# A change to a kernel

A Trainium2 kernel in Tile for eight cores. Each change is traced through the code before it is run; then its result is given, and at the end why.

## The inputs

From the reference program:

~~~python
D_MODEL = 2048
BATCH = 1
SEQ = 256
DEPTH = 1
N_HEADS = 16
HEAD_DIM = 128
D_LIN = N_HEADS * HEAD_DIM
CONV_QKV = 4
CHUNK = 64
POOL_WINDOWS = (2, 4, 8, 16)
N_POOL_GROUPS = len(POOL_WINDOWS)
D_POOL = D_MODEL
POOL_GROUP_DIM = D_POOL // N_POOL_GROUPS
D_FF = 5632
CONV_FFN = 3
EPS = 1e-6
D_IN_PROJ = 4 * D_LIN + 2 * N_HEADS + D_POOL + 2 * D_MODEL
kernel_name = "hybrid_gdn_pool_convglu_trunk"
_drawn_inputs = setup_float32
def setup_float32(seed: int = 0) -> dict:
    key = jax.random.key(0)
    ks = jax.random.split(key, 20)
    f32 = jnp.float32
    def nrm(k, shape, scale):
        return jax.random.normal(k, shape, f32) * scale
    def gain(k, shape):
        return 1.0 + 0.02 * jax.random.normal(k, shape, f32)
    x = jax.random.normal(ks[0], (BATCH, SEQ, D_MODEL), f32)
    a_init = jax.random.uniform(ks[4], (DEPTH, N_HEADS), f32, 1.0, 16.0)
    dt = jnp.exp(jax.random.uniform(ks[5], (DEPTH, N_HEADS), f32, np.log(1e-3), np.log(1e-1)))
    dt_bias = dt + jnp.log(-jnp.expm1(-dt))
    return {
        "x": x,
        "norm_mix_w": gain(ks[1], (DEPTH, D_MODEL)),
        "w_in": nrm(ks[2], (DEPTH, D_MODEL, D_IN_PROJ), D_MODEL ** -0.5),
        "conv_qkv_w": nrm(ks[3], (DEPTH, CONV_QKV, 3 * D_LIN), CONV_QKV ** -0.5),
        "a_log": jnp.log(a_init),
        "dt_bias": dt_bias,
        "gdn_norm_w": gain(ks[6], (DEPTH, HEAD_DIM)),
        "pool_w": nrm(ks[7], (DEPTH, N_POOL_GROUPS, POOL_GROUP_DIM, POOL_GROUP_DIM), POOL_GROUP_DIM ** -0.5),
        "pool_scale": gain(ks[8], (DEPTH, D_POOL)),
        "w_out": nrm(ks[9], (DEPTH, D_MODEL, D_MODEL), D_MODEL ** -0.5),
        "norm_ffn_w": gain(ks[10], (DEPTH, D_MODEL)),
        "w_up": nrm(ks[11], (DEPTH, D_MODEL, 2 * D_FF), D_MODEL ** -0.5),
        "conv_ffn_w": nrm(ks[12], (DEPTH, CONV_FFN, D_FF), CONV_FFN ** -0.5),
        "conv_ffn_b": nrm(ks[13], (DEPTH, D_FF), 0.02),
        "w_down": nrm(ks[14], (DEPTH, D_FF, D_MODEL), D_FF ** -0.5),
        "norm_final_w": gain(ks[15], (D_MODEL,)),
    }
def setup_float32(seed=0):
    import zlib
    import numpy as np
    out = dict(_drawn_inputs(seed))
    spreads = {}
    factors = {'norm_mix_w': 3.73,
     'gdn_norm_w': 26.761,
     'pool_scale': 22.147,
     'norm_ffn_w': 15.191,
     'conv_ffn_b': 21.378,
     'norm_final_w': 7.545}
    for name, (base, spread) in spreads.items():
        noise = np.random.default_rng([zlib.crc32(name.encode()), seed]).standard_normal(out[name].shape)
        drawn = base * np.exp(spread * noise) if base else spread * noise
        out[name] = __import__('jax').numpy.asarray(drawn.astype(out[name].dtype))
    for name, factor in factors.items():
        out[name] = (out[name] * factor).astype(out[name].dtype)
    return out
def setup_inputs():
    return {k: jnp.asarray(v).astype(jnp.bfloat16) for k, v in setup_float32(0).items()}
~~~

## The kernel

This version passes the check below. Parts that the changes do not touch are left out, as marked.

~~~python
import numpy as np
import ml_dtypes
import concourse.bass as bass
from concourse import mybir
AL = mybir.AluOpType
AF = mybir.ActivationFunctionType
BF = mybir.dt.bfloat16
F32 = mybir.dt.float32
I32 = mybir.dt.int32
EPS = 1e-6
G8 = [list(range(8))]
AX8 = ("core_a", "core_b", "hbm")
NL = (1, 2, 4, 8, 16, 32, 64)
def input_shard_spec():
    return {
        "a_log": (None, AX8),
        "dt_bias": (None, AX8),
        "pool_w": (None, ("core_a", "core_b"), None, "hbm"),
        "pool_scale": (None, AX8),
        "w_out": (None, None, AX8),
        "norm_ffn_w": (None, AX8),
        "conv_ffn_w": (None, None, AX8),
# ... lines 23 to 29 left out
    def negmask(s):
        bi, bj = i[:, None] // s, i[None, :] // s
        return -((bi % 2 == 1) & (bj == bi - 1)).astype(np.float32)
# ... lines 33 to 48 left out
def kernel(tc, ins, outs):
    nc = tc.nc
    V, S, P, T, SY = nc.vector, nc.scalar, nc.gpsimd, nc.tensor, nc.sync
    id_np, cb_np, pm_np = _tables()
    id_d = nc.inline_tensor(id_np, "idtab")
    cb_d = nc.inline_tensor(cb_np, "cbtab")
    pm_d = nc.inline_tensor(pm_np, "pmtab")
    x = ins["x"][0]
    w_in = ins["w_in"][0]
    w_up = ins["w_up"][0]
    with (
        tc.sbuf_pool(name="wt", bufs=1) as wp,
        tc.sbuf_pool(name="sb", bufs=1) as sb,
        tc.psum_pool(name="ps", bufs=1) as pp,
    ):
        def pj(shape, dt=F32, name="pj"):
            return pp.tile(shape, dt, name=name, tag="pj", bufs=3)
        def ch(shape, dt=F32, name="ch"):
            return pp.tile(shape, dt, name=name, tag="ch", bufs=3)
        def gd(shape, dt=F32, name="gd"):
            return pp.tile(shape, dt, name=name, tag="gd", bufs=2)
        xt = [sb.tile([128, 2048], BF, name=f"xt{b}", tag="b4", bufs=7) for b in range(2)]
        idt = sb.tile([128, 384], BF, name="idt")
        ident, triu, ones = idt[:, 0:128], idt[:, 128:256], idt[:, 256:384]
        triuE = idt[:, 128:384]
        nwr = sb.tile([16, 128], BF, name="nwr")
        rows = sb.tile([5, 128], BF, name="rows")
        adt = sb.tile([128, 4], BF, name="adt")
        cwr = sb.tile([4, 3, 256], BF, name="cwr", tag="rw")
        SY.dma_start(out=idt[:], in_=id_d[:, :])
        S.dma_start(out=nwr[:], in_=ins["norm_mix_w"][0].rearrange("(k p) -> k p", p=128))
        for b in range(2):
            for hh, q in ((0, SY), (1, S)):
                q.dma_start(out=xt[b][:, hh * 1024:(hh + 1) * 1024], in_=x[b * 128:(b + 1) * 128, hh * 1024:(hh + 1) * 1024])
        S.preload_act_table_set("natural_log_exp_and_others")
        zt = sb.tile([128, 128], BF, name="zt")
        V.memset(zt[:], 0.0)
        warm = pp.tile([128, 128], F32, name="warm", tag="gd", bufs=2)
        for i in range(32):
            T.matmul(warm[:], lhsT=zt[:], rhs=zt[:], start=True, stop=True)
        pid = SY.partition_id()
        pid_p = P.partition_id()
        def arena(name, n, tag):
            return wp.tile([128, n], BF, name=name, tag=tag)
        def view(t, off, c, k=16):
            return t[:, off:off + k * c].rearrange("p (k c) -> p k c", c=c)
        arA = arena("arA", 12288, "A")
        arB = arena("arB", 4096, "B")
        arC = arena("arC", 16384, "C")
        arG = arena("arG", 12288, "G")
        arE = arena("arE", 8192, "E")
        arK = arena("arK", 3976, "K")
        nmt = arK[:, 3080:3976].rearrange("p (l c) -> p l c", l=7)
        WINDOW = 4
        flight = []
        def bulk(out, in_):
            d = SY.dma_start(out=out, in_=in_)
            if len(flight) >= WINDOW:
                tc.add_manual_dep(d.ins, flight[-WINDOW].ins.name, mybir.DependencyInfo(mybir.DependencyClass.Sync, mybir.DependencyReason.DATA), reason="window")
            flight.append(d)
        def wload(t, src, off, width, pieces, dma=None):
            n = 16 // pieces
            for i in range(pieces):
                (dma or SY.dma_start)(
                    out=t[:, i * n:(i + 1) * n, 0:width],
                    in_=src[i * n * 128:(i + 1) * n * 128, off].rearrange("(k p) c -> p k c", p=128),
                )
        def wseg(t, slot, off, pieces=4):
            v = view(t, slot * 4096, 256)
            wload(v, w_in, bass.ds(off, 256), 256, pieces)
            return v
        cb = arK[:, 512:640]
        SY.dma_start(out=cb, in_=cb_d[:, :])
        wk = wseg(arA, 0, pid * 256 + 2048)
        SY.dma_start(out=cwr[:], in_=ins["conv_qkv_w"][0].rearrange("t (s r) -> t s r", s=3)[:, :, bass.ds(pid * 256, 256)])
        wba = view(arK, 0, 32)
        SY.dma_start(out=wba, in_=w_in[:, 8192:8224].rearrange("(k p) c -> p k c", p=128))
        SY.dma_start(out=adt[:, 0:2], in_=ins["a_log"][0:1, :].to_broadcast([128, 2]))
        SY.dma_start(out=adt[:, 2:4], in_=ins["dt_bias"][0:1, :].to_broadcast([128, 2]))
        wpp = wseg(arA, 1, pid * 256 + 8224)
        pmt = arK[:, 640:1026]
        SY.dma_start(out=pmt, in_=pm_d[bass.ds(pid, 1), :, :].rearrange("o p c -> (o p) c"))
        wq = wseg(arA, 2, pid * 256)
        wv = wseg(arB, 0, pid * 256 + 4096)
        SY.dma_start(out=rows[0:2, :], in_=ins["norm_ffn_w"][0].rearrange("(k p) -> k p", p=128))
        SY.dma_start(out=rows[2:4, :], in_=ins["pool_scale"][0].rearrange("(k p) -> k p", p=128))
        SY.dma_start(out=rows[4:5, :], in_=ins["gdn_norm_w"][:, :])
        plw = view(arK, 1544, 256, 4)
        SY.dma_start(out=plw, in_=ins["pool_w"][0, 0].rearrange("(k p) c -> p k c", p=128))
        wz = wseg(arC, 0, pid * 256 + 6144)
        wga = wseg(arC, 1, pid * 256 + 10272)
        wgb = wseg(arC, 2, pid * 256 + 12320)
        xo = view(arK, 2568, 256, 2)
        fwr = sb.tile([4, 704], BF, name="fwr", tag="rw")
        SY.dma_start(out=fwr[0:3, :], in_=ins["conv_ffn_w"][0])
        SY.dma_start(out=fwr[3:4, :], in_=ins["conv_ffn_b"][:, :])
        fnw = sb.tile([128, 256], BF, name="fnw")
        SY.dma_start(out=fnw[:], in_=ins["norm_final_w"][:].rearrange("(o f) -> o f", o=1).to_broadcast([128, 256]))
        wo = view(arC, 12288, 256)
        wload(wo, ins["w_out"][0], slice(0, 256), 256, 4)
        wg = view(arG, 0, 768)
        wload(wg, w_up, bass.ds(pid * 704, 704), 704, 16, dma=bulk)
        late = {}
        def load_up():
            t = arena("aru", 12288, "A")
            late["u"] = view(t, 0, 704)
            wload(late["u"], w_up, bass.ds(pid * 704 + 5632, 704), 704, 16, dma=bulk)
        def load_down():
# ... lines 157 to 160 left out
            P.tensor_copy(out=late["d"][0][0:1, 0:5:4, 0:1], in_=xall[0][0:1, 0:2, 0:1])
            wd = ins["w_down"][0]
            for i in range(6):
                d = late["d"][i]
                if i < 5:
                    for h in range(2):
                        bulk(d[:, h * 4:h * 4 + 4], wd.rearrange("(r q) c -> q r c", q=704)[i * 128:(i + 1) * 128, h * 4:h * 4 + 4])
                else:
                    for h in range(2):
                        bulk(d[h * 64:(h + 1) * 64], wd.rearrange("(j h q) c -> h q j c", h=2, q=704)[h, 640:704])
        lev = cb[:, 0:128]
        mhalf = sb.tile([128, 1], F32, name="mhalf")
        V.memset(mhalf[:], -0.5)
        onef = sb.tile([8, 1], F32, name="onef")
        V.memset(onef[:], 1.0)
        onec = sb.tile([128, 1], BF, name="onec")
        V.memset(onec[:], 1.0)
        raw = sb.tile([128, 3, 2, 259], BF, name="raw")
        V.memset(raw[:, :, :, 0:3], 0.0)
        gp = sb.tile([128, 6, 258], BF, name="gp")
        V.memset(gp[:, :, 0:2], 0.0)
        def rsqrt(src, n, name):
            a = sb.tile([128, n], I32, name=f"ri_{name}")
            y = sb.tile([128, n], F32, name=f"ry_{name}")
            xh = sb.tile([128, n], F32, name=f"rx_{name}")
            t = sb.tile([128, n], F32, name=f"rt_{name}")
            V.tensor_scalar(out=a[:], in0=src.bitcast(I32), scalar1=1, scalar2=None, op0=AL.logical_shift_right)
            V.tensor_scalar(out=y[:].bitcast(I32), in0=a[:], scalar1=-1, scalar2=0x5F3759DF, op0=AL.mult, op1=AL.add)
            V.tensor_scalar(out=xh[:], in0=src, scalar1=-0.5, scalar2=None, op0=AL.mult)
            for i in range(3):
                V.tensor_tensor(out=t[:], in0=y[:], in1=y[:], op=AL.mult)
                V.tensor_tensor(out=t[:], in0=t[:], in1=xh[:], op=AL.mult)
                V.scalar_tensor_tensor(out=y[:], in0=t[:], scalar=1.5, in1=y[:], op0=AL.add, op1=AL.mult)
            return y
        def rpow(src, n, name):
            y = sb.tile([128, n], F32, name=f"rp_{name}")
            P.tensor_tensor(out=y[:], in0=src, in1=mhalf[:].to_broadcast([128, n]), op=AL.pow)
            return y
        def hilo(src, n, name):
            hl = sb.tile([128, 2, n], BF, name=f"hl_{name}")
            V.tensor_copy(out=hl[:, 0], in_=src)
            V.tensor_tensor(out=hl[:, 1], in0=src, in1=hl[:, 0], op=AL.subtract)
            return hl
        pv = gd([128, 16], BF, name="pv")
        T.transpose(out=pv[:], in_=nwr[:, :], identity=ident[0:16, 0:16])
        nw = sb.tile([128, 16], F32, name="nw")
        V.tensor_copy(out=nw[:], in_=pv[:])
        hT = sb.tile([128, 16, 256], BF, name="hT")
        ss0 = sb.tile([128, 3], F32, name="ss0")
        jx = sb.tile([128, 2048], BF, name="jx", tag="b4", bufs=7)
        ms = sb.tile([128, 2], F32, name="ms0")
        with tc.manual_schedule(engines={mybir.EngineType.Activation, mybir.EngineType.DVE}):
            pid_v = V.partition_id()
            for b in range(2):
                if b == 0:
                    S.activation(out=jx[:], in_=xt[b][:], func=AF.Square, accum_out=ss0[:, b:b + 1])
                bs = slice(b * 128, (b + 1) * 128)
                for g in range(2):
                    pt = (ch if b == 1 and g == 1 else pj)([128, 8, 128], BF, name="pt")
                    for k in range(8):
                        T.transpose(out=pt[:, k, :], in_=xt[b][:, (g * 8 + k) * 128:(g * 8 + k + 1) * 128], identity=ident)
                    if b == 0 or g == 0:
                        V.tensor_tensor(out=hT[:, g * 8:g * 8 + 8, bs], in0=pt[:], in1=nw[:, g * 8:g * 8 + 8].unsqueeze(2).to_broadcast([128, 8, 128]), op=AL.mult)
                    else:
                        for k in range(8):
                            S.activation(out=hT[:, 8 + k, bs], in_=pt[:, k, :], func=AF.Copy, scale=nw[:, 8 + k:9 + k])
            S.activation(out=jx[:, 0:1024], in_=xt[1][:, 0:1024], func=AF.Square, accum_out=ss0[:, 1:2])
            V.tensor_tensor_reduce(out=jx[:, 1024:2048], in0=xt[1][:, 1024:2048], in1=xt[1][:, 1024:2048], scale=1.0, scalar=0.0, op0=AL.mult, op1=AL.add, accum_out=ss0[:, 2:3])
            V.tensor_tensor(out=ss0[:, 1:2], in0=ss0[:, 1:2], in1=ss0[:, 2:3], op=AL.add)
            V.tensor_scalar(out=ms[:], in0=ss0[:, 0:2], scalar1=1.0 / 2048, scalar2=EPS, op0=AL.mult, op1=AL.add)
            for b in range(2):
                V.tensor_copy(out=xo[:, b, :], in_=xt[b][:, bass.ds(pid_v * 256, 256)])
# ... lines 233 to 236 left out
        cwv = sb.tile([128, 24], BF, name="cwv")
        V.tensor_copy(out=cwv[:], in_=pc[:])
        dg = arE[:, 0:3072].rearrange("p (a b) -> p a b", b=128)
        def build_dg(s):
            P.tensor_tensor(
                out=dg[:, s * 8:(s + 1) * 8, :],
                in0=ident.unsqueeze(1).to_broadcast([128, 8, 128]),
                in1=cwv[:, s * 8:(s + 1) * 8].unsqueeze(2).to_broadcast([128, 8, 128]),
                op=AL.mult,
            )
        yqk = arE[:, 3072:4096].rearrange("p (s h t) -> p s h t", s=2, h=2)
        sq = sb.tile([128, 2, 2, 256], BF, name="sq", tag="c2", bufs=2)
        sse = sb.tile([128, 2, 2, 2], F32, name="sse")
        LT = sb.tile([128, 2, 384], BF, name="LT")
        PT = sb.tile([128, 2, 384], BF, name="PT")
        U, X = [None, None], [None, None]
        epsq = sb.tile([128, 2, 2], F32, name="epsq")
        yb = sb.tile([128, 2, 256], BF, name="yb", tag="u1")
        hold = {}
        po = [None, None]
        with tc.manual_schedule(engines={mybir.EngineType.Pool}):
            wsel = sb.tile([128, 16, 4], BF, name="wsel")
            for k in range(2):
                P.tensor_copy(out=wsel[:, :, 2 * k:2 * k + 2], in_=wba[:, :, bass.ds(pid_p * 2 + 16 * k, 2)])
            rstd = rpow(ms[:], 2, "x")
            build_dg(1)
            build_dg(0)
            build_dg(2)
        rhl = hilo(rstd[:], 2, "x")
        rB = sb.tile([128, 256], F32, name="rB")
        rB2 = rB[:].unsqueeze(1).to_broadcast([128, 2, 256])
        def half_mm(wt, b, ps, o):
            for kt in range(16):
                T.matmul(ps[:, o, :], lhsT=wt[:, kt, o * 128:(o + 1) * 128], rhs=hT[:, kt, b * 128:(b + 1) * 128], start=kt == 0, stop=kt == 15)
        def half_post(ps, b, name):
            sc = sb.tile([128, 2, 128], BF, name=f"sc_{name}", tag="sc", bufs=2)
            V.tensor_tensor(out=sc[:], in0=ps[:], in1=rB[:, b * 128:(b + 1) * 128].unsqueeze(1).to_broadcast([128, 2, 128]), op=AL.mult)
            th = sb.tile([128, 2, 128], BF, name=f"th_{name}", tag="tg", bufs=2)
            S.activation(out=th[:], in_=sc[:], func=AF.Tanh, scale=0.5)
            return sc, th
        def gate(wt, b, name, between=None):
            ps = pj([128, 2, 128], name=name)
            half_mm(wt, b, ps, 0)
            if between is not None:
                between()
            half_mm(wt, b, ps, 1)
            return half_post(ps, b, name)
        def gate_z(b, between=None):
            return z_gate(*gate(wz, b, "pz", between))
        def z_post(ps, b):
            return z_gate(*half_post(ps, b, "pz"))
        def z_gate(sc, th):
            zz = sb.tile([128, 2, 128], BF, name="zz", bufs=1)
            V.scalar_tensor_tensor(out=zz[:], in0=th[:], scalar=1.0, in1=sc[:], op0=AL.add, op1=AL.mult)
            return zz
        def gate_a(b, zz, between=None):
            sc, th = gate(wga, b, "pga", between)
            g0 = sb.tile([128, 2, 128], BF, name="g0", bufs=1)
            V.scalar_tensor_tensor(out=g0[:], in0=th[:], scalar=1.0, in1=zz[:], op0=AL.add, op1=AL.mult)
            g1 = sb.tile([128, 2, 128], BF, name=f"g1{b}")
            V.tensor_scalar(out=g1[:], in0=g0[:], scalar1=gw[:], scalar2=None, op0=AL.mult)
            return g1
        def gate_b(b):
            sc, th = gate(wgb, b, "pgb")
            ybg = sb.tile([128, 2, 128], BF, name=f"ybg{b}")
            V.scalar_tensor_tensor(out=ybg[:], in0=th[:], scalar=1.0, in1=yb[:, :, b * 128:(b + 1) * 128], op0=AL.add, op1=AL.mult)
            return ybg
        mixT, xall, rstB, resid, r8 = ([None] * 2 for _ in range(5))
        def onorm(b):
            sso = sb.tile([128, 2], F32, name=f"sso{b}")
            junk = sb.tile([128, 128], BF, name="junk", bufs=2)
            for h in range(2):
                S.activation(out=junk[:], in_=po[b][:, h, :], func=AF.Square, accum_out=sso[:, h:h + 1])
            fo = sb.tile([128, 2], F32, name=f"fo{b}")
            V.scalar_tensor_tensor(out=fo[:], in0=sso[:], scalar=1.0 / 128, in1=epsq[:, b, :], op0=AL.mult, op1=AL.add)
            fr = rpow(fo[:], 2, f"o{b}")
            on = sb.tile([128, 2, 128], BF, name="on", bufs=1)
            for h in range(2):
                S.activation(out=on[:, h, :], in_=po[b][:, h, :], func=AF.Copy, scale=fr[:, h:h + 1])
            return on
        def mix(b, on, g1, ybg):
            pt = gd([128, 2, 128], BF, name="pto")
            for h in range(2):
                T.transpose(out=pt[:, h, :], in_=on[:, h, :], identity=ident)
            m0 = sb.tile([128, 2, 128], BF, name="m0", bufs=1)
            V.tensor_tensor(out=m0[:], in0=pt[:], in1=g1[:], op=AL.mult)
            mx = sb.tile([128, 256], BF, name=f"mx{b}")
            V.tensor_tensor(out=mx[:].rearrange("p (h t) -> p h t", h=2), in0=m0[:], in1=ybg[:], op=AL.add)
            return mx
        def conv_post(s, h, pcv):
            th = sb.tile([128, 256], F32, name="th", tag="f2", bufs=2)
            S.activation(out=th[:], in_=pcv[h][:], func=AF.Tanh, scale=0.5)
            V.scalar_tensor_tensor(out=yqk[:, s, h, :], in0=th[:], scalar=1.0, in1=pcv[h][:], op0=AL.add, op1=AL.mult)
            S.activation(out=sq[:, s, h, :], in_=yqk[:, s, h, :], func=AF.Square)
        def conv_mm(s, h, j, pcv):
            T.matmul(pcv[h][:], lhsT=dg[:, (s * 2 + h) * 4 + j, :], rhs=raw[:, s, h, j:j + 256], start=j == 0, stop=j == 3)
        def norms(s):
            pss = gd([128, 2, 2], name="pss")
            for b in range(2):
                for h in range(2):
                    T.matmul(pss[:, b, h:h + 1], lhsT=sq[:, s, h, b * 128:(b + 1) * 128], rhs=onec[:], start=True, stop=True)
            V.tensor_scalar(out=sse[:, s], in0=pss[:], scalar1=4 * EPS, scalar2=None, op0=AL.add)
        def gram_mm(s, h, pool=gd):
            pg = pool([128, 384], name="pg")
            T.matmul(pg[:, 0:256], lhsT=yqk[:, 1, h, 0:128], rhs=yqk[:, s, h, :], start=True, stop=True)
            T.matmul(pg[:, 256:384], lhsT=yqk[:, 1, h, 128:256], rhs=yqk[:, s, h, 128:256], start=True, stop=True)
            return pg
        def gram_post(h, pg, dst, cj, DT):
            V.scalar_tensor_tensor(out=dst[:, h, 0:256], in0=pg[:, 0:256], scalar=cj[:, 0, h:h + 1], in1=DT[:, h, 0:256], op0=AL.mult, op1=AL.mult)
            return V.scalar_tensor_tensor(out=dst[:, h, 256:384], in0=pg[:, 256:384], scalar=cj[:, 1, h:h + 1], in1=DT[:, h, 256:384], op0=AL.mult, op1=AL.mult)
        def stream():
            ps = pj([128, 2, 256], name="pu")
# ... lines 349 to 352 left out
            u = sb.tile([128, 2, 256], BF, name="u", tag="u1")
            for b in range(2):
                S.activation(out=u[:, b, :], in_=ps[:, b, :], func=AF.Copy, scale=rstd[:, b:b + 1])
            def proj(ps, wt, o):
                for kt in range(16):
                    T.matmul(ps[:, o, :], lhsT=wt[:, kt, o * 128:(o + 1) * 128], rhs=hT[:, kt, :], start=kt == 0, stop=kt == 15)
                    yield
            pq = pj([128, 2, 256], name="pp0")
            yield from proj(pq, wq, 0)
            pld = sb.tile([128, 512], BF, name="pld")
# ... lines 363 to 369 left out
            pall = [sb.tile([128, 8, 256], BF, name=f"pall{m}", tag="b4", bufs=7) for m in range(2)]
# ... lines 371 to 396 left out
            for b in range(2):
                sl = PT[:, :, 256 * b:256 * b + 128]
                P.affine_select(out=sl, in_=sl, pattern=[[0, 2], [1, 128]], compare_op=AL.is_ge, fill=0.0, base=0, channel_multiplier=-1)
            pz = pj([128, 2, 128], name="pz")
            half_mm(wz, 0, pz, 0)
# ... lines 402 to 410 left out
            th = sb.tile([128, 2, 256], F32, name="th", tag="f2", bufs=2)
            S.activation(out=th[:], in_=pcv[:], func=AF.Tanh, scale=0.5)
            yv = sb.tile([128, 2, 256], BF, name="yv")
# ... lines 414 to 419 left out
            psel = sb.tile([128, 2, 2, 256], BF, name="psel", tag="c2", bufs=2)
# ... lines 421 to 428 left out
        st_ = stream()
        def fill(n):
            for _ in range(n):
                if next(st_, 0) == 0:
                    break
        with tc.manual_schedule(engines={mybir.EngineType.PE}):
            ps = [[(pj if b == 0 else ch)([128, 128], name=f"pp1{o}{b}") for b in range(2)] for o in range(2)]
            def k_mm(g, b):
                for kt in range(g * 8, g * 8 + 8):
                    for o in range(2):
                        T.matmul(ps[o][b][:], lhsT=wk[:, kt, o * 128:(o + 1) * 128], rhs=hT[:, kt, b * 128:(b + 1) * 128], start=kt == 0, stop=kt == 15)
# ... lines 440 to 456 left out
            ba = sb.tile([128, 2, 4], F32, name="ba")
            V.tensor_tensor(out=ba[:], in0=pba[:], in1=rstd[:].unsqueeze(2).to_broadcast([128, 2, 4]), op=AL.mult)
            adf = sb.tile([128, 4], F32, name="adf")
            V.tensor_copy(out=adf[:], in_=adt[:])
            nea = sb.tile([128, 2], F32, name="nea")
            S.activation(out=nea[:], in_=adf[:, 0:2], func=AF.Exp)
            xa = sb.tile([128, 2, 2], F32, name="xa")
            V.tensor_tensor(out=xa[:], in0=ba[:, :, 2:4], in1=adf[:, 2:4].unsqueeze(1).to_broadcast([128, 2, 2]), op=AL.add)
            nab = sb.tile([128, 2, 2], F32, name="nab")
            V.scalar_tensor_tensor(out=nab[:], in0=xa[:], scalar=-1.0, in1=xa[:], op0=AL.mult, op1=AL.min)
            ex = sb.tile([128, 2, 2], F32, name="ex")
            S.activation(out=ex[:], in_=nab[:], func=AF.Exp)
            ln = sb.tile([128, 2, 2], F32, name="ln")
            S.activation(out=ln[:], in_=ex[:], func=AF.Ln, bias=1.0)
            sp = sb.tile([128, 2, 2], F32, name="sp")
            V.scalar_tensor_tensor(out=sp[:], in0=xa[:], scalar=0.0, in1=ln[:], op0=AL.max, op1=AL.add)
            gg = sb.tile([128, 2, 2], F32, name="gg")
            V.scalar_tensor_tensor(out=gg[:], in0=sp[:], scalar=-1.0, in1=nea[:].unsqueeze(1).to_broadcast([128, 2, 2]), op0=AL.mult, op1=AL.mult)
            tb0 = sb.tile([128, 2, 2], F32, name="tb0")
            tbi = sb.tile([128, 2, 2], F32, name="tbi")
            V.scalar_tensor_tensor(out=tbi[:], in0=ln[:], scalar=0.0, in1=ba[:, :, 0:2], op0=AL.mult, op1=AL.add)
            S.activation(out=tb0[:], in_=tbi[:], func=AF.Tanh, scale=0.5)
            beta = sb.tile([128, 2, 2], F32, name="beta")
            V.tensor_scalar(out=beta[:], in0=tb0[:], scalar1=0.5, scalar2=0.5, op0=AL.mult, op1=AL.add)
            ghl = hilo(gg[:].rearrange("p b h -> p (b h)"), 4, "g")
            fill(9)
            pcv = [ch([128, 256], name=f"pcv{h}") for h in range(2)]
            for h in range(2):
# ... lines 485 to 495 left out
                for i in range(2):
                    T.matmul(pgg[:, h, :], lhsT=ghl[:, i, h:h + 1].to_broadcast([128, 128]), rhs=triuE, start=i == 0, stop=False)
                    T.matmul(pgg[:, h, 128:256], lhsT=ghl[:, i, 2 + h:3 + h].to_broadcast([128, 128]), rhs=triu, start=False, stop=i == 1)
            gcol = sb.tile([128, 2, 2], F32, name="gcol")
            V.tensor_copy(out=gcol[:], in_=pgc[:])
            DT = sb.tile([128, 2, 384], BF, name="DT")
            for h in range(2):
                E = sb.tile([128, 384], F32, name="E", tag="f2", bufs=2)
                if h == 0:
                    V.tensor_scalar(out=E[:, 0:256], in0=pgg[:, h, :], scalar1=gcol[:, 0, h:h + 1], scalar2=0.0, op0=AL.subtract, op1=AL.min)
                    V.tensor_scalar(out=E[:, 256:384], in0=pgg[:, h, 128:256], scalar1=gcol[:, 1, h:h + 1], scalar2=0.0, op0=AL.subtract, op1=AL.min)
                else:
                    S.activation(out=E[:, 0:256], in_=pgg[:, h, :], func=AF.Relu, scale=-1.0, bias=gcol[:, 0, h:h + 1])
                    S.activation(out=E[:, 256:384], in_=pgg[:, h, 128:256], func=AF.Relu, scale=-1.0, bias=gcol[:, 1, h:h + 1])
                S.activation(out=DT[:, h, :], in_=E[:], func=AF.Exp, scale=1.0 if h == 0 else -1.0)
            hold["DT"] = DT
            pgs = [gram_mm(1, 0), gram_mm(1, 1, ch)]
            fill(9)
            norms(1)
            cc_ = sb.tile([128, 2, 2], F32, name="cc_")
            V.reciprocal(out=cc_[:], in_=sse[:, 1])
            cj = sb.tile([128, 2, 2], F32, name="cj")
            V.tensor_tensor(out=cj[:], in0=cc_[:], in1=beta[:], op=AL.mult)
            hold["cj"] = cj
            for li in range(7):
                V.tensor_scalar(out=nmt[:, li, :], in0=lev, scalar1=float(li), scalar2=-1.0, op0=AL.is_equal, op1=AL.mult)
            for h in range(2):
                lt_last = gram_post(h, pgs[h], LT, cj, DT)
            diag = LT[:].rearrange("p h (b t) -> p h b t", t=128)[:, :, 0:3:2, :]
            LS = []
            for li in range(7):
                t = arE[:, 4096 + 512 * li:4608 + 512 * li].rearrange("p (h b t) -> p h b t", h=2, b=2)
                (V if li < 3 else P).tensor_tensor(out=t, in0=diag, in1=nmt[:, li, :].unsqueeze(1).unsqueeze(1).to_broadcast([128, 2, 2, 128]), op=AL.mult)
                LS.append(t)
            rsk = rpow(sse[:, 1].rearrange("p b h -> p (b h)"), 4, "k")
            rtk = sb.tile([128, 4], F32, name="rtk")
            mk = sb.tile([128, 1], F32, name="mk")
            with tc.issue_after(lt_last.ins):
                V.tensor_copy(out=mk[:], in_=pmt[:, 384:385])
                V.tensor_tensor(out=rtk[:], in0=rsk[:], in1=sse[:, 1].rearrange("p b h -> p (b h)"), op=AL.mult)
            fill(14)
            pls = []
            for b in range(2):
                pl = ch([128, 2, 128], BF, name="pl")
                for h in range(2):
                    T.transpose(out=pl[:, h, :], in_=LS[0][:, h, b, :], identity=ident)
                pls.append(pl)
            for b in range(2):
                XU = sb.tile([128, 2, 2, 128], BF, name=f"XU{b}", bufs=2)
                V.tensor_tensor(out=XU[:, 0], in0=pls[b][:], in1=ident.unsqueeze(1).to_broadcast([128, 2, 128]), op=AL.add)
                V.tensor_tensor(out=XU[:, 1], in0=LS[0][:, :, b, :], in1=ident.unsqueeze(1).to_broadcast([128, 2, 128]), op=AL.add)
                X[b], U[b] = XU[:, 0], XU[:, 1]
            fill(5)
            for li in range(1, 7):
                last = li == 6
                W = []
                for b in range(2):
                    p1 = ch([128, 2, 128], name="p1")
                    for h in range(2):
                        T.matmul(p1[:, h, :], lhsT=LS[li][:, h, b, :], rhs=X[b][:, h, :], start=True, stop=True)
                    w = sb.tile([128, 2, 128], BF, name=f"W{b}", bufs=2)
                    V.tensor_tensor(out=w[:], in0=p1[:], in1=ident.unsqueeze(1).to_broadcast([128, 2, 128]), op=AL.add)
                    W.append(w)
                fill(4)
                for b in range(2):
                    XU = sb.tile([128, 2, 2, 128], BF, name=f"XU{b}", bufs=2)
                    if not last:
                        px = ch([128, 2, 128], name="p2x")
                        for h in range(2):
# ... lines 565 to 569 left out
                    if b == 0:
                        V.tensor_copy(out=XU[:, 1], in_=pu[:])
                    else:
                        S.copy(out=XU[:, 1], in_=pu[:])
                    X[b], U[b] = XU[:, 0], XU[:, 1]
                fill(3)
            fill(1000)
            vh = sb.tile([128, 2, 2, 128], BF, name="vh")
            for b in range(2):
# ... lines 579 to 582 left out
            vec = sb.tile([128, 5], F32, name="vec")
            V.tensor_copy(out=vec[:], in_=pv2[:, 0:5])
            hps = sb.tile([128, 2], F32, name="hps")
            V.tensor_scalar(out=hps[:], in0=vec[:, 2:4], scalar1=0.5, scalar2=None, op0=AL.mult)
            gw = sb.tile([128, 1], F32, name="gw")
            V.tensor_scalar(out=gw[:], in0=vec[:, 4:5], scalar1=0.25, scalar2=None, op0=AL.mult)
            pf = gd([128, 6, 4], BF, name="pf")
            for i in range(6):
                m = 128 if i < 5 else 64
                T.transpose(out=pf[0:m, i, :], in_=fwr[:, i * 128:i * 128 + m], identity=ident[0:4, 0:4])
            fv = sb.tile([128, 6, 4], F32, name="fv")
# ... lines 594 to 601 left out
            w1 = sb.tile([128, 2, 128], BF, name="w1")
            S.copy(out=w1[:], in_=pw[:])
            def first_po():
                po[0] = gd([128, 2, 128], name="po0")
                for h in range(2):
                    T.matmul(po[0][:, h, :], lhsT=PT[:, h, 0:128], rhs=w1[:, h, :], start=True, stop=True)
# ... lines 608 to 610 left out
            mx = mix(0, on, g1, ybg)
        def allgather(dst, src):
            with tc.collective(replica_groups=G8, shared_outs=[dst[:]], sems=1) as cc:
                (rv,) = cc.sems
                inc = cc.remote_dma_broadcast_einops(dst[:], src[:], remote_sem=rv, repeat="R p f -> S p R f")
                cc.wait_inc(rv, inc, acquire=[dst[:]])
        def arena4(name):
            return sb.tile([128, 8, 256], BF, name=name, tag="b4", bufs=7)
# ... lines 619 to 621 left out
        def wout(b):
            x1w[b] = sb.tile([128, 256], BF, name=f"x1w{b}")
            sqx[b] = sb.tile([128, 2, 128], BF, name="sqx", bufs=1)
            x1T[b] = sb.tile([128, 2, 128], BF, name="x1T", bufs=1)
            for o in range(2):
                ps = (pj, ch)[o]([128, 128], name=f"pwo{o}")
                T.matmul(ps[:], lhsT=xo[:, b, o * 128:(o + 1) * 128], rhs=ident, start=True, stop=False)
                for kt in range(16):
                    T.matmul(ps[:], lhsT=wo[:, kt, o * 128:(o + 1) * 128], rhs=mixT[b][:, kt // 2, (kt % 2) * 128:(kt % 2) * 128 + 128], start=False, stop=kt == 15)
                V.tensor_scalar(out=x1w[b][:, o * 128:(o + 1) * 128], in0=ps[:], scalar1=vec[:, o:o + 1], scalar2=None, op0=AL.mult)
                S.activation(out=sqx[b][:, o, :], in_=ps[:], func=AF.Square)
                V.tensor_copy(out=x1T[b][:, o, :], in_=ps[:])
        def wout_rows(b):
            pr = gd([1, 128], name="prr")
            for o in range(2):
                T.matmul(pr[:], lhsT=onec[:], rhs=sqx[b][:, o, :], start=o == 0, stop=o == 1)
            rr[b] = sb.tile([1, 128], F32, name=f"rr{b}")
            V.tensor_copy(out=rr[b][:], in_=pr[:])
        def wout_resid(b):
            pt = gd([128, 256], BF, name="ptx")
            for o in range(2):
                T.transpose(out=pt[:, o * 128:(o + 1) * 128], in_=x1T[b][:, o, :], identity=ident)
            x1k[b] = sb.tile([128, 256], BF, name=f"x1k{b}")
            S.copy(out=x1k[b][:], in_=pt[:])
        class Coll:
            def __init__(self, dsts):
                self.cm = tc.collective(replica_groups=G8, shared_outs=[d[:] for d in dsts], sems=len(dsts))
                self.cc = self.cm.__enter__()
                self.idx = {id(d): n for n, d in enumerate(dsts)}
                self.inc = {}
            def send(self, dst, src, pat="R p f -> S p R f"):
                n = self.idx[id(dst)]
                self.inc[n] = self.cc.remote_dma_broadcast_einops(dst[:], src, remote_sem=self.cc.sems[n], repeat=pat)
            def wait(self, dst):
                n = self.idx[id(dst)]
                self.cc.wait_inc(self.cc.sems[n], self.inc[n], acquire=[dst[:]])
            def close(self):
                self.cm.__exit__(None, None, None)
        def rms_col(b):
            pq = gd([128, 1], name="pq")
            T.matmul(pq[:], lhsT=r8[b][:], rhs=onef[:], start=True, stop=True)
            ms = sb.tile([128, 1], F32, name=f"msf{b}")
            V.tensor_scalar(out=ms[:], in0=pq[:], scalar1=1.0 / 2048, scalar2=EPS, op0=AL.mult, op1=AL.add)
            rs[b] = rpow(ms[:], 1, f"f{b}")
            return ms
        def rms_split(b, ms):
            irs = sb.tile([128, 1], F32, name=f"irs{b}")
            V.tensor_tensor(out=irs[:], in0=ms[:], in1=rs[b][:], op=AL.mult)
            return hilo(rs[b][:], 1, f"f{b}"), irs
        def rms_bcast(b, rhl):
            pB = gd([128, 128], name="pB")
            for i in range(2):
                T.matmul(pB[:], lhsT=rhl[:, i, :].to_broadcast([128, 128]), rhs=ident, start=i == 0, stop=i == 1)
            rstB[b] = sb.tile([128, 128], F32, name=f"rstB{b}")
            V.tensor_copy(out=rstB[b][:], in_=pB[:])
        act = [[None] * 3 for _ in range(2)]
        def act_alloc(b):
            act[b] = [sb.tile([128, 2, 128], BF, name=f"act{b}{k}", tag=f"ac{k}", bufs=1) for k in range(3)]
        ag = [[None] * 3 for _ in range(2)]
        def up_mm(b, pg, w, i):
            for kt in range(16):
                T.matmul(pg[:], lhsT=w[:, kt, i * 128:i * 128 + 128], rhs=xall[b][:, kt // 2, (kt % 2) * 128:(kt % 2) * 128 + 128], start=kt == 0, stop=kt == 15)
        def ffn_tile(b, i, mid=None):
            pg = pj([128, 128], name="pgt")
            up_mm(b, pg, wg, i)
            if mid is not None:
                mid()
            if i == 5:
                return pg, pg
            pu = ch([128, 128], name="put")
            up_mm(b, pu, late["u"], i)
            return pg, pu
        SLOT = {0: (0, 0), 5: (0, 1), 1: (1, 0), 2: (1, 1), 3: (2, 0), 4: (2, 1)}
        def gate_post(b, i, pq, fill=None):
            pg, pu = pq
            m = 128 if i < 5 else 64
            V.tensor_tensor(out=gp[0:m, i, 2 + b * 128:130 + b * 128], in0=pg[0:m, :], in1=rstB[b][0:m, :], op=AL.mult)
            t1 = sb.tile([128, 128], F32, name="t1", tag="tt", bufs=4)
            if fill is not None:
                fill()
            V.tensor_scalar(out=t1[0:m, :], in0=gp[0:m, i, b * 128:b * 128 + 128], scalar1=fv[0:m, i, 0:1], scalar2=fv[0:m, i, 3:4], op0=AL.mult, op1=AL.add)
            t2 = sb.tile([128, 128], F32, name="t2", tag="tt", bufs=4)
            V.scalar_tensor_tensor(out=t2[0:m, :], in0=gp[0:m, i, b * 128 + 1:b * 128 + 129], scalar=fv[0:m, i, 1:2], in1=t1[0:m, :], op0=AL.mult, op1=AL.add)
            t3 = sb.tile([128, 128], F32, name="t3", tag="tt", bufs=4)
            V.scalar_tensor_tensor(out=t3[0:m, :], in0=gp[0:m, i, b * 128 + 2:b * 128 + 130], scalar=fv[0:m, i, 2:3], in1=t2[0:m, :], op0=AL.mult, op1=AL.add)
            ge = sb.tile([128, 128], F32, name="ge", bufs=3)
            if i < 5:
                S.activation(out=ge[:], in_=t3[:], func=AF.Gelu)
            else:
                S.activation(out=ge[64:128, :], in_=t3[0:64, :], func=AF.Gelu)
            return b, i, pu, ge
        def up_post(q):
            b, i, pu, ge = q
            k, hf = SLOT[i]
            if i < 5:
                V.tensor_tensor(out=act[b][k][:, hf, :], in0=pu[:], in1=ge[:], op=AL.mult)
            else:
                tl = sb.tile([128, 128], BF, name="tl", bufs=1)
                V.tensor_tensor(out=tl[64:128, :], in0=pu[64:128, :], in1=ge[64:128, :], op=AL.mult)
                S.activation(out=act[b][k][0:64, hf, :], in_=tl[64:128, :], func=AF.Copy, scale=mk[0:64, :])
                V.tensor_scalar(out=act[b][k][64:128, hf, :], in0=tl[64:128, :], scalar1=mk[64:128, :], scalar2=None, op0=AL.mult)
        def last_tiles(b, mid=None):
            pa, pb = [pj([128, 128], name="pgt") for _ in range(2)]
            ua, ub = [ch([128, 128], name="put") for _ in range(2)]
            up_mm(b, pa, wg, 3)
            up_mm(b, pb, wg, 4)
            if mid is not None:
                mid()
            up_mm(b, ua, late["u"], 3)
            up_mm(b, ub, late["u"], 4)
            return (pa, ua), (pb, ub)
        def act_src(b, k):
            return act[b][k].rearrange("p j t -> p (j t)")
        def x1_scaled(b, irs):
            xs = sb.tile([128, 2, 256], BF, name=f"xs{b}", tag="xs", bufs=1)
            V.tensor_scalar(out=xs[:, 0], in0=x1k[b][:], scalar1=irs[:], scalar2=None, op0=AL.mult)
            V.scalar_tensor_tensor(out=xs[:, 1], in0=x1k[b][:], scalar=irs[:], in1=xs[:, 0], op0=AL.mult, op1=AL.subtract)
            return xs
        def down(b, xs, ts):
            pd = [ch([128, 128], name="pd"), pj([128, 128], name="pd")]
            def mm(n, lhsT, rhs, start=False, stop=False):
                T.matmul(pd[n][:], lhsT=lhsT, rhs=rhs[:, n * 128:(n + 1) * 128], start=start, stop=stop)
            def tile_mm(n, i):
                k, hf = SLOT[i]
                for r in range(8):
                    mm(n, ag[b][k][:, r, hf * 128:hf * 128 + 128], late["d"][i][:, r, :], stop=i == 4 and r == 7)
            for n in range(2):
                for i in range(2):
                    mm(n, ident, xs[:, i, :], start=i == 0)
                tile_mm(n, 0)
                for j in range(4):
                    mm(n, ts[:, j, :], late["d"][5][:, j, :])
            for n in range(2):
                tile_mm(n, 1)
                tile_mm(n, 2)
            for n in range(2):
                tile_mm(n, 3)
                tile_mm(n, 4)
            return pd
        def tail_sum(b):
            ts = sb.tile([128, 4, 128], BF, name="ts", bufs=1)
            tv = ag[b][0].rearrange("p (j h) t -> p j h t", h=2)
            V.tensor_tensor(out=ts[:], in0=tv[:, :, 0, 128:256], in1=tv[:, :, 1, 128:256], op=AL.add)
            return ts
        ssf, x2, ga, s8 = ([None] * 2 for _ in range(4))
        def square(b, pd, n):
            if n == 0:
                ssf[b] = sb.tile([128, 2], F32, name=f"ssf{b}")
                x2[b] = [sb.tile([128, 128], BF, name=f"x2{b}{m}") for m in range(2)]
            jk = sb.tile([128, 128], BF, name="jk", bufs=2)
            S.activation(out=jk[:], in_=pd[n][:], func=AF.Square, scale=rs[b][:], accum_out=ssf[b][:, n:n + 1])
            V.scalar_tensor_tensor(out=x2[b][n][:], in0=pd[n][:], scalar=rs[b][:], in1=fnw[:, n * 128:(n + 1) * 128], op0=AL.mult, op1=AL.mult)
        def gath_alloc(b):
            gt = arena4(f"gath{b}")
            gt = gt[:].rearrange("p r c -> p (r c)")
            ga[b] = [gt[:, n * 1024:(n + 1) * 1024].rearrange("p (r c) -> p r c", c=128) for n in range(2)]
            s8[b] = sb.tile([128, 8, 2], F32, name=f"s8{b}")
        def final_rms(b):
            sm = sb.tile([128, 1], F32, name=f"sm{b}")
            V.reduce_sum(out=sm[:], in_=s8[b][:].rearrange("p r n -> p (r n)"), axis=mybir.AxisListType.X)
            ms = sb.tile([128, 1], F32, name=f"msz{b}")
            V.tensor_scalar(out=ms[:], in0=sm[:], scalar1=1.0 / 2048, scalar2=EPS, op0=AL.mult, op1=AL.add)
            return rpow(ms[:], 1, f"z{b}")
        def store(b, rz, on_act):
            of = arena4(f"of{b}")
            for h in range(2):
                for n in range(2):
                    dst, src = of[:, h * 4:h * 4 + 4, n * 128:(n + 1) * 128], ga[b][n][:, h * 4:h * 4 + 4, :]
                    if on_act and h == 1:
                        S.activation(out=dst, in_=src, func=AF.Copy, scale=rz[:])
                    else:
                        V.tensor_scalar(out=dst, in0=src, scalar1=rz[:], scalar2=None, op0=AL.mult)
            ov = outs[0][0, b * 128:(b + 1) * 128, :]
            SY.dma_start(out=ov[:, 0:1024], in_=of[:, 0:4].rearrange("p r c -> p (r c)"))
            (S if on_act else SY).dma_start(out=ov[:, 1024:2048], in_=of[:, 4:8].rearrange("p r c -> p (r c)"))
        with tc.manual_schedule(engines={mybir.EngineType.PE, mybir.EngineType.Pool, mybir.EngineType.DVE}):
            pr = ch([128, 2, 128], name="pr")
            for h in range(2):
                T.matmul(pr[:, h, :], lhsT=LT[:, h, 128:256], rhs=w1[:, h, :], start=True, stop=True)
            r2 = sb.tile([128, 2, 128], BF, name="r2")
            V.tensor_tensor(out=r2[:], in0=vh[:, 1], in1=pr[:], op=AL.subtract)
            w2 = sb.tile([128, 2, 128], BF, name="w2")
            def second_w():
                pw2 = ch([128, 2, 128], name="pw2")
                for h in range(2):
                    T.matmul(pw2[:, h, :], lhsT=U[1][:, h, :], rhs=r2[:, h, :], start=True, stop=True)
                S.copy(out=w2[:], in_=pw2[:])
            zz = gate_z(1, second_w)
            po[1] = gd([128, 2, 128], name="po1")
            for h in range(2):
                T.matmul(po[1][:, h, :], lhsT=PT[:, h, 128:256], rhs=w1[:, h, :], start=True, stop=False)
                T.matmul(po[1][:, h, :], lhsT=PT[:, h, 256:384], rhs=w2[:, h, :], start=False, stop=True)
            on1 = onorm(1)
            xall[0] = arena4("xall0")
            r8[0] = sb.tile([8, 128], F32, name="r80")
            mixT[1] = arena4("mixT1")
            ca = Coll([xall[0], r8[0], mixT[1]])
            def first_out():
                wout(0)
                ca.send(xall[0], x1w[0][:])
# ... lines 822 to 825 left out
            ybg = gate_b(1)
            ca.wait(xall[0])
            load_down()
            ca.wait(r8[0])
            act_alloc(0)
            st = {}
            def mid_a0():
                st["mx"] = mix(1, on1, g1, ybg)
                ca.send(mixT[1], st["mx"][:])
                st["ms"] = rms_col(0)
                V.tensor_copy(out=wg[:, :, 704:768], in_=late["u"][:, :, 640:704])
            pg0 = ffn_tile(0, 0, mid_a0)
            pg5 = ffn_tile(0, 5)
            rhl, irs0 = rms_split(0, st["ms"])
            rms_bcast(0, rhl)
            q0 = gate_post(0, 0, pg0)
            ca.wait(mixT[1])
            ca.close()
            pg1 = ffn_tile(0, 1)
            q5 = gate_post(0, 5, pg5, lambda: up_post(q0))
            for k in range(3):
                ag[0][k] = arena4(f"ag0{k}")
                if k == 0:
                    xall[1] = arena4("xall1")
            r8[1] = sb.tile([8, 128], F32, name="r81")
            cb_ = Coll([ag[0][0], xall[1], r8[1], ag[0][1], ag[0][2]])
            q1 = gate_post(0, 1, pg1, lambda: up_post(q5))
            cb_.send(ag[0][0], act_src(0, 0))
            up_post(q1)
            wout(1)
            cb_.send(xall[1], x1w[1][:])
            pg2 = ffn_tile(0, 2)
            q2 = gate_post(0, 2, pg2)
            xs0 = x1_scaled(0, irs0)
            st = {}
            def mid_a3():
                wout_rows(1)
                cb_.send(r8[1], rr[1][:], "R p f -> S (R p) f")
                wout_resid(1)
            pg3, pg4 = last_tiles(0, mid_a3)
            q3 = gate_post(0, 3, pg3, lambda: up_post(q2))
            cb_.wait(ag[0][0])
            cb_.send(ag[0][1], act_src(0, 1))
            ts0 = tail_sum(0)
            q4 = gate_post(0, 4, pg4)
            up_post(q3)
            up_post(q4)
            cb_.send(ag[0][2], act_src(0, 2))
            cb_.wait(xall[1])
            cb_.wait(r8[1])
            ms1 = rms_col(1)
            cb_.wait(ag[0][1])
            cb_.wait(ag[0][2])
            cb_.close()
            pd = down(0, xs0, ts0)
            rhl, irs1 = rms_split(1, ms1)
            xs1 = x1_scaled(1, irs1)
            rms_bcast(1, rhl)
            act_alloc(1)
            for n in range(2):
                square(0, pd, n)
            gath_alloc(0)
            for k in range(3):
                ag[1][k] = arena4(f"ag1{k}")
            cd = Coll([s8[0], ga[0][0], ga[0][1], ag[1][0], ag[1][1], ag[1][2]])
            cd.send(s8[0], ssf[0][:])
            cd.send(ga[0][0], x2[0][0][:])
            cd.send(ga[0][1], x2[0][1][:])
            pg0 = ffn_tile(1, 0)
            q0 = gate_post(1, 0, pg0)
            cd.wait(s8[0])
            cd.wait(ga[0][0])
            cd.wait(ga[0][1])
            pg5 = ffn_tile(1, 5)
            q5 = gate_post(1, 5, pg5, lambda: up_post(q0))
            rz = final_rms(0)
            pg1 = ffn_tile(1, 1)
            q1 = gate_post(1, 1, pg1, lambda: up_post(q5))
            cd.send(ag[1][0], act_src(1, 0))
            store(0, rz, False)
            pg2 = ffn_tile(1, 2)
            q2 = gate_post(1, 2, pg2, lambda: up_post(q1))
            pg3, pg4 = last_tiles(1)
            cd.wait(ag[1][0])
            ts1 = tail_sum(1)
            q3 = gate_post(1, 3, pg3, lambda: up_post(q2))
            cd.send(ag[1][1], act_src(1, 1))
            q4 = gate_post(1, 4, pg4)
            up_post(q3)
            up_post(q4)
            cd.send(ag[1][2], act_src(1, 2))
            cd.wait(ag[1][1])
            cd.wait(ag[1][2])
            cd.close()
            pd = down(1, xs1, ts1)
            gath_alloc(1)
            ce = Coll([s8[1], ga[1][0], ga[1][1]])
            square(1, pd, 0)
            ce.send(ga[1][0], x2[1][0][:])
            square(1, pd, 1)
            ce.send(s8[1], ssf[1][:])
            ce.send(ga[1][1], x2[1][1][:])
            ce.wait(s8[1])
            rz = final_rms(1)
            ce.wait(ga[1][0])
            ce.wait(ga[1][1])
            ce.close()
            store(1, rz, True)
~~~

## The check

Each version is built for the chip and then run in the instruction-level simulator with its race detector on. The run must end, and the outputs must be finite and agree with the reference within bounds. A version can fail by a data race, a semaphore race, a deadlock, NaN or inf, wrong values, a read of memory that it has not written, or a refusal by the build. The simulator fills memory that was never written with NaN and refuses most reads of bytes that still belong to an earlier tile. Tile gives a tile its slot at its first write; tiles of one tag take their slots in the order in which the code first writes them, while other ready work may be reordered; a deadlock over slots is found when the kernel is built.

## Change 1, to the kernel above

~~~diff
--- before.py
+++ after.py
@@ -75,11 +75,12 @@
         rows = sb.tile([5, 128], BF, name="rows")
         adt = sb.tile([128, 4], BF, name="adt")
         cwr = sb.tile([4, 3, 256], BF, name="cwr", tag="rw")
-        SY.dma_start(out=idt[:], in_=id_d[:, :])
-        S.dma_start(out=nwr[:], in_=ins["norm_mix_w"][0].rearrange("(k p) -> k p", p=128))
         for b in range(2):
             for hh, q in ((0, SY), (1, S)):
                 q.dma_start(out=xt[b][:, hh * 1024:(hh + 1) * 1024], in_=x[b * 128:(b + 1) * 128, hh * 1024:(hh + 1) * 1024])
+            if b == 0:
+                SY.dma_start(out=idt[:], in_=id_d[:, :])
+                S.dma_start(out=nwr[:], in_=ins["norm_mix_w"][0].rearrange("(k p) -> k p", p=128))
         S.preload_act_table_set("natural_log_exp_and_others")
         zt = sb.tile([128, 128], BF, name="zt")
         V.memset(zt[:], 0.0)
@@ -204,13 +205,13 @@
         pv = gd([128, 16], BF, name="pv")
         T.transpose(out=pv[:], in_=nwr[:, :], identity=ident[0:16, 0:16])
         nw = sb.tile([128, 16], F32, name="nw")
-        V.tensor_copy(out=nw[:], in_=pv[:])
         hT = sb.tile([128, 16, 256], BF, name="hT")
         ss0 = sb.tile([128, 3], F32, name="ss0")
         jx = sb.tile([128, 2048], BF, name="jx", tag="b4", bufs=7)
         ms = sb.tile([128, 2], F32, name="ms0")
         with tc.manual_schedule(engines={mybir.EngineType.Activation, mybir.EngineType.DVE}):
             pid_v = V.partition_id()
+            V.tensor_copy(out=nw[:], in_=pv[:])
             for b in range(2):
                 if b == 0:
                     S.activation(out=jx[:], in_=xt[b][:], func=AF.Square, accum_out=ss0[:, b:b + 1])
@@ -510,7 +511,7 @@
                 S.activation(out=DT[:, h, :], in_=E[:], func=AF.Exp, scale=1.0 if h == 0 else -1.0)
             hold["DT"] = DT
             pgs = [gram_mm(1, 0), gram_mm(1, 1, ch)]
-            fill(9)
+            fill(13)
             norms(1)
             cc_ = sb.tile([128, 2, 2], F32, name="cc_")
             V.reciprocal(out=cc_[:], in_=sse[:, 1])
@@ -533,7 +534,7 @@
             with tc.issue_after(lt_last.ins):
                 V.tensor_copy(out=mk[:], in_=pmt[:, 384:385])
                 V.tensor_tensor(out=rtk[:], in0=rsk[:], in1=sse[:, 1].rearrange("p b h -> p (b h)"), op=AL.mult)
-            fill(14)
+            fill(17)
             pls = []
             for b in range(2):
                 pl = ch([128, 2, 128], BF, name="pl")
@@ -737,7 +738,7 @@
             V.tensor_scalar(out=xs[:, 0], in0=x1k[b][:], scalar1=irs[:], scalar2=None, op0=AL.mult)
             V.scalar_tensor_tensor(out=xs[:, 1], in0=x1k[b][:], scalar=irs[:], in1=xs[:, 0], op0=AL.mult, op1=AL.subtract)
             return xs
-        def down(b, xs, ts):
+        def down(b, xs, ts, mid=None):
             pd = [ch([128, 128], name="pd"), pj([128, 128], name="pd")]
             def mm(n, lhsT, rhs, start=False, stop=False):
                 T.matmul(pd[n][:], lhsT=lhsT, rhs=rhs[:, n * 128:(n + 1) * 128], start=start, stop=stop)
@@ -751,6 +752,8 @@
                 tile_mm(n, 0)
                 for j in range(4):
                     mm(n, ts[:, j, :], late["d"][5][:, j, :])
+            if mid is not None:
+                mid()
             for n in range(2):
                 tile_mm(n, 1)
                 tile_mm(n, 2)
@@ -873,11 +876,13 @@
             cb_.send(ag[0][2], act_src(0, 2))
             cb_.wait(xall[1])
             cb_.wait(r8[1])
-            ms1 = rms_col(1)
             cb_.wait(ag[0][1])
+            def mid_down():
+                st["ms"] = rms_col(1)
+            pd = down(0, xs0, ts0, mid_down)
             cb_.wait(ag[0][2])
             cb_.close()
-            pd = down(0, xs0, ts0)
+            ms1 = st["ms"]
             rhl, irs1 = rms_split(1, ms1)
             xs1 = x1_scaled(1, irs1)
             rms_bcast(1, rhl)
~~~

### Trace

1. The hunks in order.
 - Hunk 1: the `idt` and `nwr` loads move behind the two loads of `xt[0]`, on the same queues SY and S.
 - Hunk 2: `V.tensor_copy(out=nw[:], in_=pv[:])` moves inside the `manual_schedule` for Activation and DVE. It touches PSUM tile `pv` (tag gd) and SBUF tile `nw`.
 - Hunk 3: `fill(9)` becomes `fill(13)` before `norms(1)`. PE order and stream progress.
 - Hunk 4: `fill(14)` becomes `fill(17)` before the `pls` transposes.
 - Hunk 5: `down` takes `mid`, called between the tile 0/tail matmuls and tiles 1 and 2.
 - Hunk 6: `rms_col(1)` moves into `mid_down`, and `down(0, ...)` moves above `cb_.wait(ag[0][2])` and `cb_.close()`. It touches `r8[1]`, one gd PSUM tile, `pd` (ch, pj), `ag[0][0..2]` and the semaphores of `cb_`.

2. Hunk 1. Who reads `idt` first? `T.transpose(out=pv[:], in_=nwr[:, :], identity=ident[0:16, 0:16])` reads both moved tiles, and it still comes later in the code. The loop runs b=0: SY loads `xt[0][:, 0:1024]`, S loads the other half, then SY `idt` and S `nwr`; b=1 loads `xt[1]`. Nothing reads `idt` or `nwr` within the loop. Tile makes the semaphores from the tile accesses, so the later start only delays the transposes. The `b4` first writes remain xt0, xt1. Closed.

3. Hunk 2. Can the DVE now be blocked in its fixed order? The copy is the first listed DVE operation of the block, before `V.tensor_tensor(out=hT..., in1=nw...)`. Its source `pv` needs only the `nwr` and `idt` DMAs and a PE transpose, none of which wait for a DVE operation of this block. `nw` is written before both of its readers, the DVE multiply and the ACT copy with `scale=nw[:, 8 + k:9 + k]`. A BF16 PSUM read by VectorE is legal. Closed by the position of the copy before the `for b` loop.

4. Hunks 3 and 4. `fill(n)` advances `st_` by up to n yields, and `fill(1000)` drains the rest. The added four and three yields shift stream work earlier against `norms(1)` and the transposes. Could the stream reach a use of `hold["cj"]` before `hold["cj"] = cj`? `hold["DT"] = DT` is set before `fill(13)`, `cj` after it. The visible part of the stream has 16 yields for `proj(pq, wq, 0)`, but lines 349-352, 363-369 and 371-396 are left out, as are lines 440-456 and 485-495, so the exact yield number cannot be formed. No printed line shows a fault here; the place remains unseen.

5. Hunk 5 by itself. The two accumulations `pd[0]` and `pd[1]` are separate PSUM tiles, from ch and pj. Does `mid` break them? `rms_col` writes a third tile, `pq = gd([128, 1], ...)`, with `start=True, stop=True`. The Trainium skill's PSUM page says that a first matmul clears the written bits of its own bank and quadrants only, and distinct live tiles do not share a bank. The partial sums of `pd` survive the interposed matmul. Closed.

6. Operands of `mid_down`. `rms_col(1)` reads `r8[1]`, whose wait `cb_.wait(r8[1])` still precedes `down`. It writes `rs[1]` through `rpow` on Pool from SBUF operands, and `st["ms"]` gets the returned tile. `st` was rebound to `{}` before `mid_a3`, and `rms_split(0, st["ms"])` ran before that, so no key is lost. `ms1 = st["ms"]` is read after `down` has called `mid`. `rms_split(1, ms1)` and `rms_bcast(1, rhl)` still come after `rs[1]`. Closed.

7. Hunk 6, the gathers that `down` reads. `tile_mm` reads `ag[b][k][:, r, hf * 128:hf * 128 + 128]` with `k, hf = SLOT[i]`. With `SLOT = {0: (0, 0), 5: (0, 1), 1: (1, 0), 2: (1, 1), 3: (2, 0), 4: (2, 1)}`:
 - i=0: `ag[0][0]`, columns 0:128. Its wait came before `tail_sum(0)`. Good.
 - tail: `ts0`, made from `ag[0][0]` after the same wait. Good.
 - i=1 and i=2: `ag[0][1]`, columns 0:128 and 128:256. `cb_.wait(ag[0][1])` stands above the new `down`. Good.
 - i=3 and i=4: `ag[0][2]`, both halves, r=0..7. This is the data of `cb_.send(ag[0][2], act_src(0, 2))`.
 Where is the wait for these bytes?

8. In the new order the lines are `cb_.wait(ag[0][1])`, `pd = down(0, xs0, ts0, mid_down)`, `cb_.wait(ag[0][2])`, `cb_.close()`. The whole of `down` is emitted at its call, so the 32 matmuls of tiles 3 and 4 (two n, two i, eight r) are issued before the wait. `mid_down` holds only `rms_col(1)`; it contains no wait for `ag[0][2]`.

9. Could another line order those reads? Each destination has its own semaphore: `sems=len(dsts)` and `self.cc.sems[n]`. For `ag[0][2]`, n=4 in `[ag[0][0], xall[1], r8[1], ag[0][1], ag[0][2]]`; the wait for n=3 proves that `ag[0][1]` landed, and says nothing about n=4. A later send cannot be covered by an earlier send's wait. The PE is under `manual_schedule`, so its matmuls keep the written order, and the later wait does not move them behind itself.

10. Could dependence tracking at this core add the order? Seven of the eight rows r of `ag[0][2]` are written by other cores' DMAs. The local evidence of their arrival is the count of the semaphore, taken by `wait_inc(..., acquire=[dst[:]])`. An acquire that follows the reads can at most make the wait come after them. Even if the local send counts as a write, its completion tells nothing about the seven peers. The skill's DMA page says that the full completion count is what shows that data has landed. So the reads and the peers' writes are unordered.

11. How near in time are they? The peers send `ag[0][2]` after `gate_post(0, 4, pg4)` and two `up_post`, while tiles 1 and 2 need only the earlier `ag[0][1]`. After that wait PE has 32 matmuls and the small `rms_col` one, about the size of a DMA's roughly 2 µs fixed cost. Either side may be first. If the read comes first, it meets a `b4` slot (bufs=7) with an older tile's bytes; if the write comes first, values may even be right. In both cases the pair is unordered, which a race detector reports without regard to luck, unless the refusal of the stale read ends the run first.

12. Remaining place: `down(1, xs1, ts1)` has both `cd.wait(ag[1][1])` and `cd.wait(ag[1][2])` before it and uses `mid=None`. Unchanged and sound.

13. Weighing. The sure fault is the read of `ag[0][2]` by tiles 3 and 4 ahead of its only wait. It exists on every schedule as an unordered pair of peer DMA write and PE read, so a data race is the first expectation. A refused stale read is the second, if the matmuls run before arrival; the unseen stream lines are a minor third. The forecast is a failure by a data race on `ag[0][2]`.

Verdict before the run: it fails with a data race (chance of passing: 5 in 100).

### Result

The version failed with a data race.

~~~text
concourse.bass_interp.WorkerRaceCondition: Worker process crashed during simulation: 1 (exit code 1), 2 (exit code 1), 3 (exit code 1), 4 (exit code 1), 5 (exit code 1), 6 (exit code 1), 7 (exit code 1), 8 (exit code 1)
Worker 1 raised bass_rust.RaceCondition: Multi-core race on ag02_1473: prior op issued by core 0, current op issued by core 0 (detected on core 0)
READ(ag02_1473) without proper synchronization with prior op WRITE(ag02_1473) that updates collective_1_88 to 18, but this READ only waited on collective_1_88 >= 16.
Prior Instruction I-1688 :  PL RemoteDMABroadcastHostgenTriggerAnt wait:S[DVE_88]>=172 out=[dt.bfloat16@ag02_1473_set:[[2048, 128], [1, 2048]]] in=[dt.bfloat16@act02_1339_set:[[256, 128], [1, 256]]] contiguous_bytes=512 remote_sem=102 remote_sem_name=collective_1_88 local_sem_update=SyncUpdate(sync_type='semaphore', id=123, ant_name='DMAHOSTGEN2_88', update_mode='sem-add-imm', update_value=16, update_reg=None) src_stride_d=0 src_stride_i=262144 src_stride_j=0 dst_stride_s=512 dst_stride_i=262144 dst_stride_j=0 dim_i=128 dim_j=1 dst_shared=False cce=0 cce_dtype=0 replica_group_size=8 port_peer_ [cut]
Current Instruction I-3549 :  PE Ldweights wait:S[DMAHOSTGEN2_88]>=64 in=[dt.bfloat16@ag02_1473_set:[[2048, 128], [1, 128]]] tile_size=(128, 128) tile_position=(0, 0)  layer=timed_kernel
Prior Instruction Traceback:
File "kernel.py", line 876, in kernel
cb_.send(ag[0][2], act_src(0, 2))
File "kernel.py", line 655, in send
self.inc[n] = self.cc.remote_dma_broadcast_einops(dst[:], src, remote_sem=self.cc.sems[n], repeat=pat)
~~~

## Trying a fix

Steps 7 to 10 found this: the Ldweights reads ag02, the send's write takes collective_1_88 to 18, and the read counted only 16. The DMAHOSTGEN2_88 wait is local. The repair must declare ag[0][2]'s arrival before down; this holds no engine, so mid_down and close stay put.

~~~diff
--- before.py
+++ after.py
@@ -878,8 +878,8 @@
             cb_.wait(r8[1])
             cb_.wait(ag[0][1])
+            cb_.wait(ag[0][2])
             def mid_down():
                 st["ms"] = rms_col(1)
             pd = down(0, xs0, ts0, mid_down)
-            cb_.wait(ag[0][2])
             cb_.close()
             ms1 = st["ms"]
~~~

With the declaration ahead of `down`, every matmul of tiles 3 and 4 waits for the count on `ag[0][2]`, while tile 0 and tiles 1 and 2 wait only for their own buffers. No tile or slot is added. The remaining risk is a second fault hidden by the first: `down` stays inside the open collective, and the larger fills run through left-out lines. The build has accepted both, so a pass is likely. Chance of passing: 90 in 100.

The patched version passed the check.

The pass confirms that the declaration before `down` orders the reads of `ag[0][2]`. It cures the fault and adds no more order than needed, since of the accesses in `down` only those of that buffer wait for its count. Nothing of the change is given up: `rms_col(1)` stays within `down`, and `cb_.close()` after it. The declaration need not stand before `down`, as the try said it must: by the same rule the end of `mid_down`, ahead of tile 3's first read, would do as well. The other hunks were not tested alone, and the patched version was not run on a chip.

## Why change 1 failed

Here `wait_inc` executes nothing by itself and, of this core's accesses of its `acquire=` buffers, binds only those that the code writes after it, so its place before the first read decides. Before the change, `cb_.wait(ag[0][2])` stood ahead of `down` and protected `tile_mm(n, 3)` and `tile_mm(n, 4)`.

On a chip harm is possible too (not run): `tile_mm` reads all eight rows r, seven pushed by peers, and no wait covers their arrival; the DMA page makes the full completion count the evidence of landed data.

The trace in hindsight. The forecast was right. Step 8, with 9 and 10, decided it.

Step 11 is false in "After that wait PE has 32 matmuls and the small `rms_col` one": the declaration holds PE at tile 1's first read, which follows `rms_col(1)`, so 32 matmuls (2 × 2 × 8) lie between. Step 3 is false in "the first listed DVE operation": `pid_v = V.partition_id()` precedes it. Step 1 counts six hunks where the diff has seven: its "Hunk 5" joins the fifth and sixth, and its "Hunk 6" is the seventh; nothing in the forecast turns on this.

The reported pair is core 0's own send and its own read; step 10 argued from the peers, which the same missing wait leaves open.

Step 4 rested on left-out stream lines; the patched version keeps `fill(13)` and `fill(17)`, so that doubt is settled for the simulator.

To carry over. When a consumer that reads several gathered buffers is moved above some of their `wait` calls, list each buffer it reads and check that the buffer's `wait_inc` is declared before the first read of that buffer.
